# Hybrid trunk: differential attention, gated linear attention and squared-ReLU MLPs

A Trainium2 kernel in Tile, and a series of changes to it. Each change is traced through the code, then its result is given.

The kernel runs a layer of eight differential-attention heads and an MLP, then a layer of four gated-linear-attention heads and an MLP, and ends with a norm. Operands are split into a high F32R part and a low remainder, so that most projections take three TensorE matmuls per weight tile, accumulated in one PSUM bank per column chunk. ScalarE and VectorE evacuate the banks, split, and apply the norms, while DMAs on the sync queue stream weights and spill results to DRAM. Python generators interleave the projection of the next head with the core of the present one. Numbered one-slot tags in `spool`, four shared `tmp` slots and the tracked dependencies between tile accesses set the order.

## The inputs

The reference program's inputs, by name, type and shape:

~~~text
x: float32 [1, 1024, 1024]
meta_tokens: float32 [16, 1024]
mix_norm_w: float32 [2, 1024]
attn_w_in: float32 [1, 1024, 3072]
attn_lambda: float32 [1, 4, 64]
attn_subln_w: float32 [1, 128]
attn_w_out: float32 [1, 1024, 1024]
gla_w_in: float32 [1, 1024, 3088]
gla_w_gate_up: float32 [1, 16, 512]
gla_gate_bias: float32 [1, 512]
gla_norm_w: float32 [1, 256]
gla_w_out: float32 [1, 1024, 1024]
mlp_norm_w: float32 [2, 1024]
mlp_w_up: float32 [2, 1024, 4096]
mlp_w_down: float32 [2, 4096, 1024]
final_norm_w: float32 [1024]
~~~

## The kernel

This version passes the check below. Parts that the changes do not touch are left out, as marked.

~~~python
import math
from contextlib import ExitStack
import concourse.bass as bass
import concourse.tile as tile
from concourse import mybir
from concourse._compat import with_exitstack
F32 = mybir.dt.float32
F32R = mybir.dt.float32r
I32 = mybir.dt.int32
U8 = mybir.dt.uint8
AF = mybir.ActivationFunctionType
ALU = mybir.AluOpType
AX = mybir.AxisListType
P = 128
D = 1024
KT = D // P
NMETA = 16
SEQ = 1024
L = SEQ + NMETA
NH = 8
GH = 4
EPS = 1e-6
LAM0 = 0.2
LEVELS = (64, 32, 16, 8, 4, 2, 1)
CH3 = ((0, 348), (348, 346), (694, 346))
CH2 = ((16, 512), (528, 512))
SP_MIXW, SP_MLPW, SP_FINW, SP_SUBW, SP_GB, SP_GNW, SP_N = 0, 16, 32, 40, 41, 45, 47
def col_chunks(n):
    if n <= 512:
        return [(0, n)]
    if n <= 1024:
        return [(0, n // 2), (n // 2, n // 2)]
    return list(CH3)
XB = tuple(range(22, 32)) + tuple(range(34, 40))
HB = (32, 33, 16, 17, 18, 19, 20, 21)
NP = 3
PAIRS = ((0, 3), (1, 4), (2, 5), (6, 7))
KPERM = (0, 1, 2, 6, 3, 4, 5, 7)
CT = ((0, 512), (512, 512))
CTAIL = ((0, 512), (512, 256), (768, 256))
@with_exitstack
def tile_hybrid_trunk(ctx, tc, hT, win, lamp, wout, gwin, gwz, gwup, gwout, wup, wdn,
                      small, ident_d, ones_d, dist_d, masks_d, out):
    nc = tc.nc
    uid = [0]
    def nm(s):
        uid[0] += 1
        return f"{s}_{uid[0]}"
    cpool = ctx.enter_context(tc.tile_pool(name="cpool", bufs=1))
    spool = ctx.enter_context(tc.tile_pool(name="spool", bufs=1))
    wpool = ctx.enter_context(tc.tile_pool(name="wpool", bufs=2))
    tpool = ctx.enter_context(tc.tile_pool(name="tpool", bufs=4))
    mpool = ctx.enter_context(tc.tile_pool(name="mpool", bufs=2))
    dpool = ctx.enter_context(tc.tile_pool(name="dpool", bufs=1, space=bass.MemoryType.DRAM))
    ppool = ctx.enter_context(tc.tile_pool(name="ppool", bufs=1, space=bass.MemoryType.PSUM))
    def slot(i, name, dt=F32, shape=(P, L)):
        return spool.tile(list(shape), dt, tag=f"s{i}", name=nm(name))
    BANKS = {"pj": 2, "s": 3, "tp": 2, "o": 1}
    def psum(tag):
        return ppool.tile([P, 512], F32, tag=tag, name=nm("ps"), bufs=BANKS[tag])
    cyc = [0]
    ALLB = ["pj", "pj", "s", "s", "s", "tp", "tp", "o"]
    def bank_any():
        t = ALLB[cyc[0] % 8]
        cyc[0] += 1
        return psum(t)
    def bank_pj():
        return psum("pj")
    def tmp(name):
        return tpool.tile([P, 520], F32, tag="tmp", name=nm(name))
    ident = cpool.tile([P, P], F32, name="ident")
    ones = cpool.tile([P, P], F32, name="ones")
    sm = cpool.tile([P, SP_N], F32, name="sm")
    nsd = cpool.tile([P, L], F32, tag="dist", name="nsd")
    one_b = cpool.tile([P, 1], F32, name="one_b")
# ... lines 76 to 83 left out
    def mlp_units(i):
        u = [(("up", i, p), None) for p in range(16)]
        return u + [(wdn[i, b, m], W7) for b in range(4) for m in range(KT)]
# ... lines 87 to 100 left out
    def w_dma(n):
        if n < len(units) and n not in raws:
# ... lines 103 to 107 left out
            raw = wpool.tile([P, KT * P], F32, tag="raw", name=nm("raw"))
# ... lines 109 to 113 left out
    def w_split(n, alloc=None):
# ... lines 115 to 121 left out
        if alloc is None:
            wh = wpool.tile([P, KT * P], F32R, tag="wh", name=nm("wh"))
# ... lines 124 to 131 left out
            wl = wpool.tile([P, KT * P], F32R, tag="wl", name=nm("wl"))
# ... lines 133 to 137 left out
    def w_use(ahead=True):
        n = used[0]
        used[0] += 1
        w_split(n)
        if ahead:
            w_dma(n + 1)
            w_split(n + 1)
            w_dma(n + 2)
        return split[n]
    def mm3(ps, w, wc, xs, c0, n, k0=0, k1=None):
        wh, wl = w
        k1 = len(xs) if k1 is None else k1
        for j in range(k0, k1):
            xh, xl = xs[j]
            w0 = wc[j]
            nc.tensor.matmul(ps[:, :n], wh[:, w0:w0 + P], xh[:, c0:c0 + n], start=j == 0, stop=False)
            nc.tensor.matmul(ps[:, :n], wl[:, w0:w0 + P], xh[:, c0:c0 + n], start=False, stop=False)
            nc.tensor.matmul(ps[:, :n], wh[:, w0:w0 + P], xl[:, c0:c0 + n], start=False,
                             stop=j == len(xs) - 1)
    KCOLS = [k * P for k in range(KT)]
    def proj(xs, chunks, evict, bank, done=None, ahead=True):
        w = w_use(ahead)
        for c0, n in chunks:
            ps = bank()
            mm3(ps, w, KCOLS, xs, c0, n)
            evict(ps, c0, n)
            if c0 + n == L and done is not None:
                done()
            yield
    def proj_k(get_x, chunks, evicts, bank):
        w = [w_use() for _ in evicts]
        pss = [[bank() for _ in chunks] for _ in evicts]
# ... lines 170 to 176 left out
        for u, ev in enumerate(evicts):
            for (c0, n), ps in zip(chunks, pss[u]):
                ev(ps, c0, n)
    def split_to(hi, lo, src):
        nc.scalar.copy(hi, src)
        nc.vector.tensor_sub(lo, src, hi.bitcast(F32))
    def drain(g):
        for _ in g:
            pass
    def make_x(h, wcol, sh, sl, s=slice(0, L)):
        xh = slot(sh, "xh", F32R)
        xl = slot(sl, "xl", F32R)
        w = sm[:, wcol:wcol + 1]
        nc.scalar.activation(xh[:, s], h[:, s], AF.Copy, scale=w)
        nc.vector.scalar_tensor_tensor(xl[:, s], h[:, s], w, xh[:, s].bitcast(F32), ALU.mult, ALU.subtract)
        return xh, xl
    def new_acc():
        return cpool.tile([P, L], F32, tag="rs", name=nm("rs"))
    def feed(acc, first, h, chunks):
        for c0, n in chunks:
            if first:
                nc.scalar.activation(acc[:, c0:c0 + n], h[:, c0:c0 + n], AF.Square)
            else:
                q = tmp("sq")
                nc.scalar.activation(q[:, :n], h[:, c0:c0 + n], AF.Square)
                nc.vector.tensor_add(acc[:, c0:c0 + n], acc[:, c0:c0 + n], q[:, :n])
    def finish_rs(acc, chunks, bank, square=False):
        for c0, n in chunks:
            ps = bank()
# ... lines 206 to 217 left out
    def small_rs(ssq, add, cnt, lo, hi):
        w = mpool.tile([P, 16], F32, tag="nrm_w", name=nm("nw"))
        r = mpool.tile([P, 16], F32, tag="nrm_r", name=nm("nr"))
        t = mpool.tile([P, 16], F32, tag="nrm_t", name=nm("nt"))
# ... lines 222 to 231 left out
        nc.vector.tensor_mul(t[:, sl], t[:, sl], w[:, sl])
        nc.vector.tensor_scalar(t[:, sl], t[:, sl], -0.5, 1.5, ALU.mult, ALU.add)
        nc.vector.tensor_mul(r[:, sl], r[:, sl], t[:, sl])
        return r
    hs = [slot(34 + m if m < 6 else m - 6 + 30, "h") for m in range(KT)]
    early = []
    for n in range(2):
        raws[n] = wpool.tile([P, KT * P], F32, tag="raw", name=nm("raw"))
        early.append((wpool.tile([P, KT * P], F32R, tag="wh", name=nm("wh")),
                      wpool.tile([P, KT * P], F32R, tag="wl", name=nm("wl"))))
        split[n] = early[n]
    def early_dma(n, a, b):
        nc.sync.dma_start(raws[n][:, a:b], units[n][0][:, a:b])
    def early_split(n, a, b):
        wh, wl = early[n]
        nc.scalar.copy(wh[:, a:b], raws[n][:, a:b])
        nc.vector.tensor_sub(wl[:, a:b], raws[n][:, a:b], wh[:, a:b].bitcast(F32))
    def load_h0(m):
        nc.sync.dma_start(hs[m], hT[m * P:(m + 1) * P, :])
    nc.sync.dma_start(sm, small)
    early_dma(0, 0, 256)
    load_h0(0)
# ... lines 254 to 263 left out
    for m in range(KT):
# ... lines 265 to 268 left out
        elif m == 2:
            early_split(0, 256, W7)
            early_split(1, 256, W7)
        xs.append(make_x(hs[m], SP_MIXW + m, 2 * m, 2 * m + 1))
    acc = rs = new_acc()
    osp = [dpool.tile([P, 2, L], F32, tag=f"osp{h}", name=f"osp{h}") for h in range(NH)]
    LO, HI = slice(0, 64), slice(64, 128)
    subw = cpool.tile([P, 1], F32, name="subw")
    nlam = cpool.tile([P, 1], F32, name="nlam")
    def ev_scaled(dst, f):
        def ev(ps, c0, n):
            nc.vector.scalar_tensor_tensor(dst[:, c0:c0 + n], ps[:, :n], f, rs[:, c0:c0 + n], ALU.mult, ALU.mult)
        return ev
    def ev_rs(dst):
        def ev(ps, c0, n):
            nc.vector.tensor_mul(dst[:, c0:c0 + n], ps[:, :n], rs[:, c0:c0 + n])
        return ev
    def split_q(h, q):
        b = 16 + 8 * (h % 2)
        Q = [slot(b + c, "Q", F32R) for c in range(2)]
        nc.scalar.copy(Q[0][LO], q[LO])
        nc.scalar.copy(Q[1][HI], q[HI])
        nc.vector.tensor_sub(Q[0][HI], q[LO], Q[0][LO].bitcast(F32))
        nc.vector.tensor_sub(Q[1][LO], q[HI], Q[1][HI].bitcast(F32))
        return Q
    def split_k(h, k):
        b = 16 + 8 * (h % 2)
        KH = [slot(b + 2 + c, "KH", F32R) for c in range(2)]
        KL = [slot(b + 4 + c, "KL", F32R) for c in range(2)]
        for c, (a, o) in enumerate(((LO, HI), (HI, LO))):
            nc.scalar.copy(KH[c][a], k[a])
            nc.vector.tensor_sub(KL[c][a], k[a], KH[c][a].bitcast(F32))
            nc.sync.dma_start(KH[c].bitcast(F32)[o], KH[c].bitcast(F32)[a])
            nc.sync.dma_start(KL[c].bitcast(F32)[o], KL[c].bitcast(F32)[a])
        return KH, KL
    def turn_v(h, v):
        V = slot(16 + 8 * (h % 2) + 6, "V", F32, (P, 8, P))
        Vm = mpool.tile([NMETA, P], F32, tag="vm", name=nm("vm"))
        for g in range(2):
            tp = psum("tp")
            for j in range(4):
                kb = 4 * g + j
                nc.tensor.transpose(tp[:, j * P:(j + 1) * P], v[:, NMETA + kb * P:NMETA + (kb + 1) * P], ident)
            nc.scalar.copy(V[:, 4 * g:4 * g + 4, :].rearrange("p a b -> p (a b)"), tp)
        tp = psum("tp")
        nc.tensor.transpose(tp[:NMETA, :P], v[:, 0:NMETA], ident)
        nc.scalar.copy(Vm, tp[:NMETA, :P])
        return V, Vm
    def att_project(h, R):
        q = slot(32, "qst")
        yield from proj(xs, CH3, ev_scaled(q, 0.125), bank_pj, lambda: R.update(Q=split_q(h, q)))
        k = slot(33, "kst")
        yield from proj(xs, CH3, ev_rs(k), bank_pj, lambda: R.update(K=split_k(h, k)))
        v = slot(32, "vst")
        yield from proj(xs, CH3, ev_rs(v), bank_pj, lambda: R.update(V=turn_v(h, v)))
    def spill(dst, t, room, c0, n):
        hi, lo = room.bitcast(F32R), t[:, :n].bitcast(F32R)
        split_to(hi, lo, t[:, :n])
        nc.sync.dma_start(dst[:, 0, c0:c0 + n], hi.bitcast(F32))
        nc.sync.dma_start(dst[:, 1, c0:c0 + n], lo.bitcast(F32))
    class Head:
        def __init__(self, h, R):
            self.h, self.R = h, R
            self.sums = mpool.tile([P, 2, 9], F32, tag="sums", name=nm("sums"))
            self.ssq = mpool.tile([P, 9], F32, tag="ssq", name=nm("ssq"))
            self.e, self.pt, self.osb = {}, {}, {}
        def score(self, i):
            if i == 0 and self.h > 0:
                nc.scalar.mul(nsd, nsd, 0.5)
            Q, (KH, KL), sums = self.R["Q"], self.R["K"], self.sums
            nk = NMETA + P * i
            off = 912 if i == 0 else 1024 - P * i
            q0 = 0 if i == 0 else NMETA + P * (i - 1)
            e = [slot(34 + 2 * (i % 3) + c, "e") for c in range(2)]
            st4 = mpool.tile([P, 16], F32, tag="mx", name=nm("mx"))
            mx = st4[:, 0:8].rearrange("p (c j) -> p c j", j=4)
            nmx, rho = st4[:, 8:10], st4[:, 10:12]
            chs = col_chunks(nk)
            for c in range(2):
                for j, (c0, n) in enumerate(chs):
                    ps = psum("s")
                    w = n
                    nc.tensor.matmul(ps[:, :w], Q[c][:, q0:q0 + P], KH[c][:, c0:c0 + w], start=True, stop=False)
                    nc.tensor.matmul(ps[:, :w], Q[c][:, q0:q0 + P], KL[c][:, c0:c0 + w], start=False, stop=True)
                    last = j == len(chs) - 1
                    nc.vector.tensor_tensor_reduce(
                        e[c][:, c0:c0 + n], ps[:, :n], nsd[:, off + c0:off + c0 + n], 1.0,
                        -3.0e38 if j == 0 else mx[:, c, j - 1:j], ALU.add, ALU.max,
                        mx[:, c, 3:4] if last else mx[:, c, j:j + 1])
                nc.vector.tensor_scalar(nmx[:, c:c + 1], mx[:, c, 3:4], -1.0, None, ALU.mult)
                nc.scalar.activation(e[c][:, :nk], e[c][:, :nk], AF.Exp, bias=nmx[:, c:c + 1],
                                     accum_out=sums[:, c, i:i + 1])
            nc.vector.reciprocal(rho[:, 0:1], sums[:, 1, i:i + 1])
            nc.vector.scalar_tensor_tensor(rho[:, 1:2], sums[:, 0, i:i + 1], nlam, rho[:, 0:1], ALU.mult, ALU.mult)
            nc.vector.scalar_tensor_tensor(e[0][:, :nk], e[1][:, :nk], rho[:, 1:2], e[0][:, :nk],
                                           ALU.mult, ALU.add)
            self.e[i] = e[0]
        def turn(self, i):
            a = self.e.pop(i)
            blocks = [(NMETA + P * b, b) for b in range(i)] + [(0, -1)]
            res = []
            for g in range(0, len(blocks), 4):
                part = blocks[g:g + 4]
                tp = psum("tp")
                pt = tmp("pt")
                w = P * len(part)
                if i == 0:
                    nc.tensor.transpose(tp[:NMETA, :P], a[:, 0:NMETA], ident)
                    nc.scalar.copy(pt[:NMETA, :P], tp[:NMETA, :P])
                else:
                    for j, (c0, b) in enumerate(part):
                        nc.tensor.transpose(tp[:, j * P:(j + 1) * P], a[:, c0:c0 + P], ident)
                    nc.scalar.copy(pt[:, :w], tp[:, :w])
                res += [(pt, j, b) for j, (_, b) in enumerate(part)]
            self.pt[i] = res
        def av(self, i):
# ... lines 385 to 387 left out
            n = len(res)
            for d, (pt, j, b) in enumerate(res):
                s = slice(j * P, (j + 1) * P)
                if b < 0:
                    nc.tensor.matmul(o[:, :P], pt[:NMETA, s], Vm, start=d == 0, stop=d == n - 1)
                else:
                    nc.tensor.matmul(o[:, :P], pt[:, s], V[:, b, :], start=d == 0, stop=d == n - 1)
            g, lo = (0, 0) if i < 4 else (1, 4)
            if g not in self.osb:
                self.osb[g] = slot((23, 31)[g], "osb", F32, (P, 5, P))
            nc.vector.tensor_copy(self.osb[g][:, i - lo, :], o[:, :P])
            nc.scalar.activation(o[:, :P], o[:, :P], AF.Square, accum_out=self.ssq[:, i:i + 1])
            if i == 3:
# ... lines 401 to 403 left out
        def norm(self, lo, hi):
            r = small_rs(self.ssq, self.sums[:, 0, :], P, lo, hi)
            ob = self.osb[lo // 4]
            for j in range(hi - lo):
                nc.vector.tensor_scalar(ob[:, j, :], ob[:, j, :], r[:, lo + j:lo + j + 1], None, ALU.mult)
            idx = list(range(lo, hi))
            while idx:
                part, idx = idx[:4], idx[4:]
                tp = psum("tp")
                w = 0
                for i in part:
                    m = NMETA if i == 0 else P
                    nc.tensor.transpose(tp[:, w:w + m], ob[:m, i - lo, :], ident[:m, :m])
                    w += m
                t0 = 0 if part[0] == 0 else NMETA + P * (part[0] - 1)
                ot = tmp("ot")
                nc.scalar.activation(ot[:, :w], tp[:, :w], AF.Copy, scale=subw)
                if self.h == NH - 1:
                    if lo == 0:
                        op0.new_o(7)
                    op0.put_o(7, ot, t0, w)
                else:
                    spill(osp[self.h], ot, ob.rearrange("p a b -> p (a b)")[:, :w] if lo == 0 or t0 == 400 else ob[:, 4, :], t0, w)
    q0t, k0t = slot(32, "qst"), slot(33, "kst")
    R0 = {}
    def first_ev(ev):
        return lambda ps, c0, n: late.append((ev, ps, c0, n))
    late = []
    for m in range(KT):
        if m == 0:
            nc.scalar.activation(acc, hs[m], AF.Square)
        else:
            sq = slot(16 + m, "sq")
            nc.scalar.activation(sq, hs[m], AF.Square)
            nc.vector.tensor_add(acc, acc, sq)
    finish_rs(acc, CH3, lambda: psum("o"))
    proj_k(lambda k: xs[k], CH3, [first_ev(ev_scaled(q0t, 0.125)), first_ev(ev_rs(k0t))], bank_any)
    for j, (ev, ps, c0, n) in enumerate(late):
        ev(ps, c0, n)
        if j == 2:
# ... lines 444 to 448 left out
    R0["V"] = turn_v(0, v0t)
    lp = tmp("lp")
    lq = mpool.tile([P, 4], F32, tag="lam", name="lq", bufs=1)
    nc.sync.dma_start(lp[:, :256], lamp)
# ... lines 453 to 457 left out
    nc.vector.tensor_sub(lq[:, 2:3], lq[:, 1:2], lq[:, 0:1])
    nc.vector.tensor_scalar(nlam, lq[:, 2:3], LAM0, None, ALU.subtract)
    nc.vector.tensor_scalar(subw, sm[:, SP_SUBW:SP_SUBW + 1], 1.0 - LAM0, None, ALU.mult)
    def reload(src, j, base, n=L):
        oh = slot(base[2 * j], "oh", F32R, (P, n))
        ol = slot(base[2 * j + 1], "ol", F32R, (P, n))
        nc.sync.dma_start(oh.bitcast(F32), src[:, 0, :])
        nc.sync.dma_start(ol.bitcast(F32), src[:, 1, :])
        return oh, ol
    class Cfg:
        def __init__(self, os, hsl, ops, tw):
            self.os, self.hsl, self.ops, self.tw = os, hsl, ops, tw
            self.subs = [(0, 260), (260, 260)] if tw == 520 else [(0, 512)]
            self.chunks = CH3 if tw == 520 else CT
            self.C = os[7:11]
            self.wop = list(os[11:16]) + list(hsl[2:4])
            self.raw = hsl[0:2]
            self.ring = (ops[0:16], os)
            self.acc = list(ops[16:20]) + list(hsl)
        def place(self, p):
            if p == 3:
                return list(self.os[:7])
            o = self.ops
            return [o[p], o[3 + 2 * p], o[4 + 2 * p], o[9 + 2 * p], o[10 + 2 * p]] + (
                [o[15 + 2 * p], o[16 + 2 * p]] if p < 2 else [o[19], "dist"])
    cfg0 = Cfg(tuple(range(16)), (32, 33, 16, 17), XB + (18, 19, 20, 21), 520)
    cfg1 = Cfg(XB, (1, 2, 3, 4), (0,) + tuple(range(5, 16)) + HB, 512)
    cfgs = (cfg0, cfg1)
    def op_slot(i, name):
        if i == "dist":
            return cpool.tile([P, L], F32R, tag="dist", name=nm(name))
        return slot(i, name, F32R)
    def build_pair(cfg, p, xa, xb):
        tw = cfg.tw
        S0, Ha, La, Hb, Lb, H1, L1 = [op_slot(i, "xop") for i in cfg.place(p)]
        t0, t1, al = slice(0, tw), slice(tw, 2 * tw), slice(0, 2 * tw)
        T1, T2, T3, T4 = [tmp("T")[:, :tw] for _ in range(4)]
        nc.vector.tensor_sub(T1, xa[:, t1], xa[:, t0])
        split_to(S0[:, t0], S0[:, t1], xa[:, t0])
        nc.vector.tensor_sub(T2, xb[:, t1], T1)
        split_to(Ha[:, t1], La[:, t1], T2)
        nc.vector.tensor_sub(T3, xb[:, t1], xa[:, t1])
        split_to(Hb[:, t0], Lb[:, t0], T3)
        nc.vector.tensor_sub(T4, xb[:, t0], T2)
        split_to(H1[:, al], L1[:, al], xb[:, al])
        split_to(Hb[:, t1], Lb[:, t1], T4)
        split_to(Ha[:, t0], La[:, t0], T1)
        return {"B11": (S0[:, t0], S0[:, t1]), "T1": (Ha[:, t0], La[:, t0]), "T2": (Ha[:, t1], La[:, t1]),
                "T3": (Hb[:, t0], Lb[:, t0]), "T4": (Hb[:, t1], Lb[:, t1]),
                "B21": (H1[:, t0], L1[:, t0]), "B22": (H1[:, t1], L1[:, t1])}
    class OutProj:
        def __init__(self, cfg, osrc, on, hsrc, hm, wcol, kpart):
            self.__dict__.update(locals())
            self.os, self.hs, self.xw, self.X = {}, {}, {}, [None] * 4
            self.chunks = cfg.chunks
            self.s = slice(0, 2 * cfg.tw)
        def load_o(self, j):
            self.os[j] = reload(self.osrc[j], j, self.cfg.os, self.on)
        def new_o(self, j):
            self.os[j] = (slot(self.cfg.os[2 * j], "oh", F32R, (P, self.on)),
                          slot(self.cfg.os[2 * j + 1], "ol", F32R, (P, self.on)))
        def put_o(self, j, t, c0, n):
            oh, ol = self.os[j]
            nc.scalar.copy(oh[:, c0:c0 + n], t[:, :n])
            nc.vector.tensor_sub(ol[:, c0:c0 + n], t[:, :n], oh[:, c0:c0 + n].bitcast(F32))
        def load_h(self, m):
            a, b, c, d = self.cfg.hsl
            h = slot((a, b, c, d, a, d, b, a)[m], "h")
            nc.sync.dma_start(h[:, self.s], self.hsrc[m])
            self.hs[m] = h
        def run(self, m, w, wc, ks, bank):
            h = self.hs[m]
            for c0, n in self.chunks:
                ps = bank()
                mm3(ps, w, wc, [self.os[k] for k in ks], c0, n)
                nc.vector.tensor_add(h[:, c0:c0 + n], ps[:, :n], h[:, c0:c0 + n])
                yield
        def partial(self):
            for m in range(NP):
                self.load_h(m)
                w = w_use()
                yield from self.run(m, w, KCOLS, range(self.kpart), bank_pj)
        def finish_m(self, m):
            h = self.hs[m]
            nc.sync.dma_start(self.hm[m], h[:, self.s])
            x = h if m < 6 else slot(self.cfg.C[m - 4], "xw")
            nc.scalar.activation(x[:, self.s], h[:, self.s], AF.Copy, scale=sm[:, self.wcol + m:self.wcol + m + 1])
            self.xw[m] = x
            for p, (a, b) in enumerate(PAIRS):
                if m == b:
                    self.X[p] = build_pair(self.cfg, p, self.xw[a], self.xw[b])
        def rest(self):
            wB = w_use(ahead=False)
            nk = KT - self.kpart
            for m in (0, 3, 1, 4, 2, 5, 6, 7):
                if m < NP:
                    drain(self.run(m, wB, [(m * nk + q) * P for q in range(nk)], range(self.kpart, KT), bank_any))
                else:
                    self.load_h(m)
                    drain(self.run(m, w_use(), KCOLS, range(KT), bank_any))
                self.finish_m(m)
    def up_raw(layer, p):
        cfg = cfgs[layer]
        r = []
        for e in range(2):
            if p % 2 == 0:
                t = wpool.tile([P, KT * P], F32, tag="raw", name=nm("raw"))
            else:
                t = slot(cfg.raw[e], "raw", F32, (P, KT * P))
            nc.sync.dma_start(t, wup[layer, 2 * p + e])
            r.append(t)
        return r
    hm0 = [dpool.tile([P, L], F32, tag=f"hm0{m}", name=f"hm0{m}") for m in range(KT)]
    hm1 = [dpool.tile([P, SEQ], F32, tag=f"hm1{m}", name=f"hm1{m}") for m in range(KT)]
    op0 = OutProj(cfg0, osp, L, [hT[m * P:(m + 1) * P, :] for m in range(KT)], hm0, SP_MLPW, 7)
    def tail0():
        for j in range(7):
            op0.load_o(j)
            yield
    R = R0
    prev = []
    for h in range(NH):
        hd = Head(h, R)
        R = {}
        fill = att_project(h + 1, R) if h + 1 < NH else tail0()
        for i in range(9):
            prev.append((hd, i))
            if len(prev) > 2:
                prev[0][0].turn(prev[0][1])
            hd.score(i)
            next(fill, None)
            if len(prev) > 2:
                o, j = prev.pop(0)
                o.av(j)
    while prev:
        o, j = prev.pop(0)
        o.turn(j)
        o.av(j)
    drain(fill)
    drain(op0.partial())
    op0.rest()
    PROD = (("A11", "B11"), ("S2", "T2"), ("S3", "T3"), ("A12", "B21"), ("A22", "T4"), ("S1", "T1"), ("S4", "B22"))
    def mlp(layer, op, hid, cfg, last_cb, tail):
        tw, subs, X = cfg.tw, cfg.subs, op.X
        raw, wops, S = {}, {}, {}
        ring = [0]
        base = used[0]
        places = [("w", "wh"), ("w", "wl"), ("w", "wh"), ("w", "wl")] + [("s", i) for i in cfg.wop]
        def get_raw(p):
            if p not in raw:
                n = base + p
                raw[p] = raws[n] if n in raws else up_raw(layer, p)
            return raw[p]
        def wop(p, i):
# ... lines 612 to 615 left out
            if kind == "w":
                o = wpool.tile([P, KT * P], F32R, tag=t, name=nm("wop"))
# ... lines 618 to 622 left out
            if name == "S2":
                S[1], S[2] = tmp("S1")[:, :512], tmp("S2")[:, :512]
                nc.vector.tensor_add(S[1], a21, a22)
                nc.vector.tensor_sub(S[2], S[1], a11)
                src = S[2]
            elif name == "S1":
                src = S[1]
            elif name == "S3":
                src = tmp("S3")[:, :512]
                nc.vector.tensor_sub(src, a11, a21)
            elif name == "S4":
                src = tmp("S4")[:, :512]
                nc.vector.tensor_sub(src, a12, S[2])
            else:
                src = {"A11": a11, "A12": a12, "A22": a22}[name]
            split_to(o[:, :512], o[:, 512:], src)
            wops[p, i] = o
            return o
        def part(ps, o, x, c0, n, kp, start, stop):
            xh, xl = x
            for q, (wi, xi) in enumerate(((0, xh), (512, xh), (0, xl))):
                nc.tensor.matmul(ps[:, :n], o[:, wi + kp * P:wi + (kp + 1) * P], xi[:, c0:c0 + n],
                                 start=start and q == 0, stop=stop and q == 2)
        rs2 = new_acc()
        bank = {}
        def product(p, i, si):
            o = wop(p, i)
            c0, n = subs[si]
            bank[i, si] = bank_any()
            for kp in range(4):
                part(bank[i, si], o, X[kp][PROD[i][1]], c0, n, kp, kp == 0, kp == 3)
        def after(i, si, C0, C1):
            c0, n = subs[si]
            ps = bank[i, si][:, :n]
            f, g = slice(c0, c0 + n), slice(tw + c0, tw + c0 + n)
            add = nc.vector.tensor_add
            if i == 0:
                nc.scalar.copy(C1[:, f], ps)
            elif i == 1:
                add(C0[:, g], ps, C1[:, f])
# ... lines 663 to 673 left out
        def done(j, C):
            c = C[:, :2 * tw]
            nc.vector.scalar_tensor_tensor(c, c, 0.0, c, ALU.max, ALU.mult)
            nc.sync.dma_start(hid[j], c)
# ... lines 678 to 730 left out
        def load_hid(j):
            r = cfg.ring[(j // 8) % 2]
            hh = slot(r[2 * (j % 8)], "hh", F32R)
            hl = slot(r[2 * (j % 8) + 1], "hl", F32R)
            for c0, n in ((0, tw), (tw, tw)):
                t = tmp("hs")[:, :n]
                c = slice(c0, c0 + n)
                nc.sync.dma_start(t, hid[j][:, c])
                nc.vector.tensor_mul(t, t, rs2[:, c])
                split_to(hh[:, c], hl[:, c], t)
            H[j] = (hh, hl)
        def evict(m, ps, c0, n):
            a = acc[m][:, c0:c0 + n]
            nc.vector.tensor_add(a, ps[:, :n], a)
# ... lines 745 to 774 left out
    hid0 = [dpool.tile([P, L], F32, tag=f"hid{j}", name=f"hid0_{j}") for j in range(32)]
    hsp = [dpool.tile([P, SEQ], F32, tag=f"hsp{m}", name=f"hsp{m}") for m in range(KT)]
    st = {"xs": [], "acc": None}
    def cb0(m, hs, _):
        h = hs[m]
        if m == 0:
            st["acc"] = new_acc()
        nc.sync.dma_start(hsp[m], h[:, NMETA:])
        st["xs"].append(make_x(h, SP_MIXW + 8 + m, XB[2 * m], XB[2 * m + 1]))
        feed(st["acc"], m == 0, h, CH3)
# ... lines 785 to 788 left out
    gsp = [dpool.tile([P, 2, SEQ], F32, tag=f"gsp{m}", name=f"gsp{m}") for m in range(KT)]
    gm = cpool.tile([P, L], F32, tag="dist", name="gla_misc")
    masks = cpool.tile([P, len(LEVELS), 64], U8, name="masks")
    mraw = tpool.tile([P, len(LEVELS) * 64], I32, tag="tmp", name="mraw")
    nc.sync.dma_start(mraw, masks_d)
    nc.vector.tensor_copy(masks.rearrange("p a b -> p (a b)"), mraw)
    REAL = slice(NMETA, L)
    gz = slot(0, "gz")
    def gla_gz():
        w, _ = w_use()
        for c0, n in CH3:
            ps = bank_pj()
            for k, (xh, xl) in enumerate(xs):
                nc.tensor.matmul(ps[:, :n], w[:, k * P:(k + 1) * P], xh[:, c0:c0 + n], start=k == 0, stop=False)
                nc.tensor.matmul(ps[:, :n], w[:, k * P:(k + 1) * P], xl[:, c0:c0 + n], start=False, stop=k == KT - 1)
            t = tmp("gzt")
            nc.scalar.copy(t[:16, :n], ps[32:48, :n])
            nc.vector.tensor_add(t[:16, :n], ps[:16, :n], t[:16, :n])
            nc.vector.tensor_mul(gz[:16, c0:c0 + n], t[:16, :n], rs[:16, c0:c0 + n])
            yield
    def gla_project(hd, R):
        b = 1 + 6 * (hd % 2)
        wg = mpool.tile([16, P], F32, tag="wg", name=nm("wg"), bufs=1)
# ... lines 812 to 821 left out
        V = [slot(b + 2 + e, "gV", F32, (P, 4, 256)) for e in range(2)]
        Vm = mpool.tile([NMETA, 256], F32, tag="vm", name=nm("gvm"))
        def turn(v, e):
            for g in range(2):
                tp = psum("tp")
                for j in range(4):
                    kb = 4 * g + j
                    nc.tensor.transpose(tp[:, j * P:(j + 1) * P],
                                        v[:, NMETA + kb * P:NMETA + (kb + 1) * P], ident)
                nc.scalar.copy(V[g][:, :, e * P:(e + 1) * P], tp.rearrange("p (a b) -> p a b", b=P))
            tp = psum("tp")
            nc.tensor.transpose(tp[:NMETA, :P], v[:, 0:NMETA], ident)
            nc.scalar.copy(Vm[:, e * P:(e + 1) * P], tp[:NMETA, :P])
# ... lines 835 to 837 left out
        G = []
        def gate(g, e):
            t = slot(13 + e, "gt")
            r = REAL
            nc.scalar.activation(t[:, r], g[:, r], AF.Abs)
            nc.scalar.activation(t[:, r], t[:, r], AF.Exp, scale=-1.0)
            nc.scalar.activation(t[:, r], t[:, r], AF.Ln, bias=one_b)
            nc.vector.scalar_tensor_tensor(t[:, r], g[:, r], 0.0, t[:, r], ALU.min, ALU.subtract)
            nc.scalar.activation(t[:, r], t[:, r], AF.Exp)
            nc.vector.tensor_mul(g[:, r], g[:, r], t[:, r])
# ... lines 848 to 852 left out
    def gla_head(hd, R):
# ... lines 854 to 865 left out
        T = {1: slot(HB[3], "T1")}
        nc.scalar.activation(T[1], t1, AF.Exp, scale=-1.0 / 16)
        yield
        A = slot(HB[4], "A", F32, (P, 8, P))
# ... lines 870 to 880 left out
        for li in reversed(range(len(LEVELS))):
            s = LEVELS[li]
            ps = psum("s")
            for c in range(8):
                c0 = NMETA + P * c
                rhs = q[:, c0:c0 + P].rearrange("p (g two s) -> p g two s", two=2, s=s)[:, :, 1, :]
                M = 64 if s == 64 else P
                nc.tensor.matmul(ps[:M, c * 64:(c + 1) * 64], k[:, c0:c0 + M], rhs, start=True, stop=True)
            t0 = 0 if s <= 8 else NMETA
            Ts = T[s][:, t0 // s:L // s] if s <= 16 else T[s]
            qv = q[:, REAL].rearrange("p (g two s) -> p g two s", two=2, s=s)[:, :, 1, :]
            kv = k[:, t0:L].rearrange("p (g two s) -> p g two s", two=2, s=s)[:, :, 0, :]
            Tk = Ts.rearrange("p (g two) -> p g two", two=2)
            Tq = (T[s][:, NMETA // s:L // s] if s <= 16 else T[s]).rearrange("p (g two) -> p g two", two=2)
            ng, nq = (L - t0) // (2 * s), SEQ // (2 * s)
            if s == 1:
                qv, kv = qv[:, :, 0], kv[:, :, 0]
# ... lines 898 to 905 left out
            M = 64 if s == 64 else P
            dst = A[:M].rearrange("p c (g two s) -> p c g two s", two=2, s=s)[:, :, :, 1, :]
            mk = masks[:M, li, :].rearrange("p (g s) -> p g s", s=s).unsqueeze(1).to_broadcast([M, 8, 64 // s, s])
            src = ps[:M].rearrange("p (c g s) -> p c g s", c=8, s=s)
            if s == 64:
                nc.scalar.copy(dst[:, :, 0, :], src[:, :, 0, :])
            else:
                nc.vector.copy_predicated(dst, mk, src)
            yield
        dec = T[128]
        khT = slot(HB[2], "khT", F32, (P, 8, P))
        khTm = gm[:NMETA, 768:896]
        for g in range(2):
            tp = psum("tp")
            for j in range(4):
                c = 4 * g + j
                nc.tensor.transpose(tp[:, j * P:(j + 1) * P], k[:, NMETA + c * P:NMETA + (c + 1) * P], ident)
            nc.scalar.copy(khT[:, 4 * g:4 * g + 4, :].rearrange("p a b -> p (a b)"), tp)
        tp = psum("tp")
        nc.tensor.transpose(tp[:NMETA, :P], k[:, 0:NMETA], ident)
        nc.scalar.copy(khTm, tp[:NMETA, :P])
        yield
        Sv = gm[:, 0:768].rearrange("p (r e) -> p r e", e=256)
        ssq = mpool.tile([P, 9], F32, tag="ssq", name=nm("gssq"))
        oS = [slot(HB[7], "oS", F32, (P, 4, 256)), slot(HB[5], "oS", F32, (P, 4, 256))]
        ps = psum("s")
        nc.tensor.matmul(ps[:, :256], khTm, Vm, start=True, stop=True)
        nc.vector.tensor_copy(Sv[:, 0, :], ps[:, :256])
        if hd == GH - 1:
            op1.new_o(6)
            op1.new_o(7)
        for c in range(8):
# ... lines 938 to 946 left out
            nc.tensor.matmul(o[:, :256], q[:, c0:c0 + P], Sv[:, c % 3, :], start=False, stop=True)
            nc.vector.tensor_copy(oS[c // 4][:, c % 4, :], o[:, :256])
            nc.scalar.activation(o[:, :256], o[:, :256], AF.Square, accum_out=ssq[:, c:c + 1])
            if c % 2 == 1:
                yield
            if c % 4 == 3:
                g = c // 4
                r = small_rs(ssq, None, 256, 4 * g, 4 * g + 4)
                for j in range(4):
                    nc.vector.tensor_scalar(oS[g][:, j, :], oS[g][:, j, :], r[:, 4 * g + j:4 * g + j + 1], None,
                                            ALU.mult)
                yield
                ots = []
                for e in range(2):
                    tp = psum("tp")
                    for j in range(4):
                        nc.tensor.transpose(tp[:, j * P:(j + 1) * P], oS[g][:, j, e * P:(e + 1) * P], ident)
                    ot = tmp("ot")
                    t0 = NMETA + 512 * g
                    nc.vector.scalar_tensor_tensor(ot[:, :512], tp, sm[:, SP_GNW + e:SP_GNW + e + 1],
                                                   G[e][:, t0:t0 + 512], ALU.mult, ALU.mult)
                    ots.append(ot)
                for e, ot in enumerate(ots):
                    if hd == GH - 1:
                        op1.put_o(6 + e, ot, 512 * g, 512)
                    else:
                        room = oS[g].rearrange("p a b -> p (a b)")[:, 512 * e:512 * e + 512]
                        spill(gsp[2 * hd + e], ot, room, 512 * g, 512)
    op1 = OutProj(cfg1, gsp, SEQ, hsp, hm1, SP_MLPW + 8, 6)
    def tail1():
        for j in range(6):
            op1.load_o(j)
            yield
    R = {}
    drain(gla_project(0, R))
    for hd in range(GH):
        core = gla_head(hd, R)
        R = {}
        fill = gla_project(hd + 1, R) if hd + 1 < GH else tail1()
        more = True
        while more:
            more = next(core, True) is None
            next(fill, None)
        drain(fill)
    drain(op1.partial())
    op1.rest()
    fin = {}
    def cb1(m, hs, ch):
        if "acc" not in fin:
            fin["acc"] = cpool.tile([P, L], F32, tag="dist", name="fin_acc")
        a = fin["acc"]
        feed(a, m == 0, hs[m], [ch])
        if m == KT - 1:
            finish_rs(a, [ch], bank_any)
            c0, n = ch
            for j in range(KT):
                hj = hs[j][:, c0:c0 + n]
                nc.vector.scalar_tensor_tensor(hj, hj, sm[:, SP_FINW + j:SP_FINW + j + 1], a[:, c0:c0 + n],
                                               ALU.mult, ALU.mult)
                nc.sync.dma_start(out[j * P:(j + 1) * P, c0:c0 + n], hj)
    hid1 = [dpool.tile([P, SEQ], F32, tag=f"hid{j}", name=f"hid1_{j}") for j in range(32)]
    mlp(1, op1, hid1, cfg1, cb1, CTAIL)
def _layout(inputs):
    import numpy as np
    f = {k: np.asarray(v) for k, v in inputs.items()}
    def units(w, order=tuple(range(KT))):
        m = w.shape[1] // P
        w = w.reshape(KT, P, m, P)[list(order)]
        return np.ascontiguousarray(w.transpose(2, 1, 0, 3)).reshape(m, P, KT * P)
    def cols(v):
        return v.reshape(-1, P).T
    hT = np.ascontiguousarray(np.concatenate([f["meta_tokens"], f["x"][0]], axis=0).T)
    gw = f["gla_w_in"][0]
    small = np.concatenate(
        [cols(f["mix_norm_w"].reshape(-1)), cols(f["mlp_norm_w"].reshape(-1)), cols(f["final_norm_w"]),
         cols(f["attn_subln_w"].reshape(-1)), cols(f["gla_gate_bias"].reshape(-1)), cols(f["gla_norm_w"].reshape(-1))],
        axis=1)
    p = np.arange(P)[:, None]
    c = np.arange(L)[None, :]
    dd = p - c + 912
    dist = (-0.5 * np.where(dd >= 0, dd, 1e30)).astype(np.float32)
    masks = np.zeros((P, len(LEVELS), 64), np.int32)
    j = np.arange(P)[:, None]
    n = np.arange(64)[None, :]
    for li, s in enumerate(LEVELS):
        masks[:, li, :] = (j // (2 * s) == n // s) & (j % (2 * s) < s)
    return {
# ... lines 1034 to 1050 left out
def kernel(**inputs):
# ... lines 1052 to 1059 left out
    for name, a in laid.items():
        arrays[f"in_{name}_dram"] = a
        args.append(nc.dram_tensor(f"in_{name}_dram", a.shape, _mybir.dt.from_np(a.dtype), kind="ExternalInput").ap())
    args.append(nc.dram_tensor("out_0_dram", (D, SEQ), _mybir.dt.float32, kind="ExternalOutput").ap())
# ... lines 1064 to 1069 left out
~~~

## The check

Each version is built for the chip and then run in the instruction-level simulator with its race detector on. The run must end, and the outputs must be finite and agree with the reference within bounds. A version can fail by a data race (a PSUM bank conflict among them), a semaphore race, a deadlock, NaN or inf, wrong values, a read of memory that it has not written, or a refusal by the build. The simulator fills memory that was never written with NaN and refuses most reads of bytes that still belong to an earlier tile. Tile gives a tile its slot at its first write; tiles of one tag take their slots in the order in which the code first writes them, while other ready work may be reordered; a deadlock over slots is found when the kernel is built.

## Change 1, to the kernel above

~~~diff
--- before.py
+++ after.py
@@ -956,7 +956,6 @@
                     nc.vector.tensor_scalar(oS[g][:, j, :], oS[g][:, j, :], r[:, 4 * g + j:4 * g + j + 1], None,
                                             ALU.mult)
                 yield
-                ots = []
                 for e in range(2):
                     tp = psum("tp")
                     for j in range(4):
@@ -965,8 +964,6 @@
                     t0 = NMETA + 512 * g
                     nc.vector.scalar_tensor_tensor(ot[:, :512], tp, sm[:, SP_GNW + e:SP_GNW + e + 1],
                                                    G[e][:, t0:t0 + 512], ALU.mult, ALU.mult)
-                    ots.append(ot)
-                for e, ot in enumerate(ots):
                     if hd == GH - 1:
                         op1.put_o(6 + e, ot, 512 * g, 512)
                     else:
~~~

The change merges the two loops over `e` in `gla_head`, so each `ot` goes to `op1.put_o` or `spill` directly after it is computed, and the list `ots` goes away. Two things are to be checked: whether every column of `oS[g]` that the `e == 1` transposes read still holds the normalised output at that point, and whether the `tmp` slots serve `ot` in the new order.

`oS[g]` has shape `(P, 4, 256)`, so 1,024 floats per partition. The transposes for one `e` read `oS[g][:, j, e * P:(e + 1) * P]`. For `e == 1` these are flat columns 128–255, 384–511, 640–767 and 896–1023. `room` for `e == 0` is flat columns 0–511, and `nc.scalar.copy(hi, src)` inside `spill` writes all of them.

For heads 0 to 2 the merged loop issues the `e == 0` transposes, then `ot`, then that copy, and only then the `e == 1` transposes. The tracked read-after-write dependency makes these wait for the copy, so there is no race, but for `j` 0 and 1 they read the gated `e == 0` result, laid out feature by token. Half of each 512-token block in `gsp[2 * hd + 1]` is therefore wrong.

Each `e` first writes one `tmp` tile, and `lo` reuses it in place, so four slots suffice. The overwritten half of the `e == 1` columns reaches `op1` as wrong values.

Verdict: it gives wrong values.

Result: the version gave wrong values.

~~~text
output 0 (1, 1024, 1024): relative error 9.407e-01 (under 2e-2 is asked for); farthest at (0, 129, 754): -31.03755760192871 for 23.953426361083984
~~~

## Change 2, to the kernel above

~~~diff
--- before.py
+++ after.py
@@ -321,8 +321,9 @@
         yield from proj(xs, CH3, ev_rs(k), bank_pj, lambda: R.update(K=split_k(h, k)))
         v = slot(32, "vst")
         yield from proj(xs, CH3, ev_rs(v), bank_pj, lambda: R.update(V=turn_v(h, v)))
-    def spill(dst, t, room, c0, n):
-        hi, lo = room.bitcast(F32R), t[:, :n].bitcast(F32R)
+    def spill(dst, t, c0, n):
+        hi = tpool.tile([P, 520], F32R, tag="tmp", name=nm("sh"))[:, :n]
+        lo = tpool.tile([P, 520], F32R, tag="tmp", name=nm("sl"))[:, :n]
         split_to(hi, lo, t[:, :n])
         nc.sync.dma_start(dst[:, 0, c0:c0 + n], hi.bitcast(F32))
         nc.sync.dma_start(dst[:, 1, c0:c0 + n], lo.bitcast(F32))
@@ -423,7 +424,7 @@
                         op0.new_o(7)
                     op0.put_o(7, ot, t0, w)
                 else:
-                    spill(osp[self.h], ot, ob.rearrange("p a b -> p (a b)")[:, :w] if lo == 0 or t0 == 400 else ob[:, 4, :], t0, w)
+                    spill(osp[self.h], ot, t0, w)
     q0t, k0t = slot(32, "qst"), slot(33, "kst")
     R0 = {}
     def first_ev(ev):
@@ -956,7 +957,6 @@
                     nc.vector.tensor_scalar(oS[g][:, j, :], oS[g][:, j, :], r[:, 4 * g + j:4 * g + j + 1], None,
                                             ALU.mult)
                 yield
-                ots = []
                 for e in range(2):
                     tp = psum("tp")
                     for j in range(4):
@@ -965,13 +965,10 @@
                     t0 = NMETA + 512 * g
                     nc.vector.scalar_tensor_tensor(ot[:, :512], tp, sm[:, SP_GNW + e:SP_GNW + e + 1],
                                                    G[e][:, t0:t0 + 512], ALU.mult, ALU.mult)
-                    ots.append(ot)
-                for e, ot in enumerate(ots):
                     if hd == GH - 1:
                         op1.put_o(6 + e, ot, 512 * g, 512)
                     else:
-                        room = oS[g].rearrange("p a b -> p (a b)")[:, 512 * e:512 * e + 512]
-                        spill(gsp[2 * hd + e], ot, room, 512 * g, 512)
+                        spill(gsp[2 * hd + e], ot, 512 * g, 512)
     op1 = OutProj(cfg1, gsp, SEQ, hsp, hm1, SP_MLPW + 8, 6)
     def tail1():
         for j in range(6):
~~~

The change has `spill` split into two new `tmp` tiles instead of the caller's `room` and `t`, and merges the two loops over `e` in `gla_head`. Two things are to be checked: whether the four `tmp` slots can serve `ot`, both split tiles and the `pt` tiles in first-write order without a deadlock, and whether `oS[g]` is intact when the `e == 1` transposes read it.

`turn(i)` makes one `pt` for every four of its `i + 1` blocks, so three for `i == 8`. The head loop runs `av` on that block before the next `turn`. `norm` reads the `osb` tile, which `av` fills after its matmuls on `pt`. In heads 0 to 6 the `tmp` first writes thus run `pt`, `pt`, `pt`, `ot`, `sh`, `sl`, and then `ot`, `sh`, `sl` for block 8.

`ot` takes the fourth slot; `sh` and `sl` take slots that finished `av` matmuls give back. The next `ot` needs the third `pt` slot or one whose readers are the split and the two DMAs just issued. In `gla_head` the order is `ot`, `sh`, `sl` for each `e`, with no `yield` between; the second `sh` can take the first `ot`'s slot after its split. Every wait points at earlier code, so no circle forms.

`spill` now writes only `hi` and `lo`, both `tmp` tiles, and `dst` in DRAM, and `put_o` writes `oh` and `ol`. Between the two sets of transposes `oS[g]` is not written, so the `e == 1` columns still hold the normalised output.

Verdict: it passes the check.

Result: the version passed the check.

## Change 3, on top of change 2

~~~diff
--- before.py
+++ after.py
@@ -509,7 +509,8 @@
     class OutProj:
         def __init__(self, cfg, osrc, on, hsrc, hm, wcol, kpart):
             self.__dict__.update(locals())
-            self.os, self.hs, self.xw, self.X = {}, {}, {}, [None] * 4
+            self.os, self.hs, self.X = {}, {}, [None] * 4
+            self.acc = None
             self.chunks = cfg.chunks
             self.s = slice(0, 2 * cfg.tw)
         def load_o(self, j):
@@ -539,14 +540,16 @@
                 w = w_use()
                 yield from self.run(m, w, KCOLS, range(self.kpart), bank_pj)
         def finish_m(self, m):
+            first = self.acc is None
+            if first:
+                self.acc = new_acc()
             h = self.hs[m]
             nc.sync.dma_start(self.hm[m], h[:, self.s])
-            x = h if m < 6 else slot(self.cfg.C[m - 4], "xw")
-            nc.scalar.activation(x[:, self.s], h[:, self.s], AF.Copy, scale=sm[:, self.wcol + m:self.wcol + m + 1])
-            self.xw[m] = x
+            feed(self.acc, first, h, self.chunks)
+            nc.scalar.activation(h[:, self.s], h[:, self.s], AF.Copy, scale=sm[:, self.wcol + m:self.wcol + m + 1])
             for p, (a, b) in enumerate(PAIRS):
                 if m == b:
-                    self.X[p] = build_pair(self.cfg, p, self.xw[a], self.xw[b])
+                    self.X[p] = build_pair(self.cfg, p, self.hs[a], self.hs[b])
         def rest(self):
             wB = w_use(ahead=False)
             nk = KT - self.kpart
@@ -582,6 +585,7 @@
         R = {}
         fill = att_project(h + 1, R) if h + 1 < NH else tail0()
         for i in range(9):
+            hd.score(i)
             prev.append((hd, i))
             if len(prev) > 2:
                 prev[0][0].turn(prev[0][1])
~~~

The change makes `finish_m` feed squares into a new `self.acc` and scale every `h` in place without the `xw` tiles, and adds an `hd.score(i)` call at the top of the head loop. Two things are to be checked: whether the single `rs` slot is free for `self.acc` and later `rs2`, and whether `nsd` carries the right slope for each head given how often `score` runs.

`new_acc` uses tag `rs` in `cpool`, which has `bufs=1`. Before `op0.rest()` the holder is `rs`, read by `ev_scaled` and `ev_rs` up to head 7's projection, inside the head loop. `finish_m(0)` then first writes `self.acc`, and `feed` uses it through `m == 7`. `rs2 = new_acc()` comes in `mlp`, called after `op0.rest()`. Each handover waits only on earlier code, so the slot is free each time.

`score` begins with `if i == 0 and self.h > 0:` and `nc.scalar.mul(nsd, nsd, 0.5)`, which halves one persistent tile in place. The loop now calls `hd.score(i)` at its top and again after `turn`, so at `i == 0` each of heads 1 to 7 halves `nsd` twice.

The second call replaces `self.e[0]`, and blocks 1 to 8 come later, so all scores that `turn` consumes see a factor of 0.25^h where one call per block gives 0.5^h. Head 1 has a quarter for a half; head 7 has 1/16384 for 1/128. The distance penalty is too weak in seven heads, and their softmax weights are wrong.

Verdict: it gives wrong values.

Result: the version gave wrong values.

~~~text
output 0 (1, 1024, 1024): relative error 9.758e-01 (under 2e-2 is asked for); farthest at (0, 981, 627): 29.757532119750977 for -17.98271369934082
~~~
